# A change to a kernel

A Trainium2 kernel in Tile. Each change is traced through the code before it is run; then its result is given, and at the end why.

## The inputs

From the reference program:

~~~python
D_MODEL = 1024
BATCH = 1
SEQ = 2048
DEPTH = 1
GRID_W = 64
CTX_LEN = 256
N_MIXERS = 2
N_A_LAYERS = (DEPTH + N_MIXERS - 1) // N_MIXERS
N_B_LAYERS = DEPTH // N_MIXERS
EPS = 1e-6
HG_EXPAND = 128
HG_HEADS = D_MODEL // HG_EXPAND
HG_DK = HG_EXPAND
HG_DV = D_MODEL // HG_HEADS
HG_F = HG_HEADS * HG_DK
CHUNK = 64
D_RNN = D_MODEL
LRU_BLOCKS = 4
LRU_BW = D_RNN // LRU_BLOCKS
LRU_CONV_W = 4
LRU_C = 8.0
D_FF = 2816
FFN_CONV_W = 3
kernel_name = "hybrid_hgrn2_rglru_convffn_prefix_dit"
_drawn_inputs = setup_inputs
def setup_inputs(seed: int = 0) -> dict:
    key = jax.random.key(seed)
    ks = iter(jax.random.split(key, 32))
    nrm = lambda shape, s: jax.random.normal(next(ks), shape, jnp.float32) * s
    D = D_MODEL
    a0 = jax.random.uniform(next(ks), (N_B_LAYERS, 2, D_RNN), jnp.float32, 0.9, 0.999)
    sig = a0 ** (1.0 / LRU_C)
    lam = jnp.log(sig) - jnp.log1p(-sig)
    return {
        "x": nrm((BATCH, SEQ, D), 1.0),
        "c": nrm((BATCH, D), 1.0),
        "ctx": nrm((BATCH, CTX_LEN, D), 1.0),
        "c_ctx": nrm((D,), 1.0),
        "w_ada": nrm((DEPTH, D, 6 * D), D ** -0.5),
        "b_ada": nrm((DEPTH, 6 * D), 0.02),
        "norm_g": 1.0 + nrm((DEPTH, 2, D), 0.02),
        "hg_w_in": nrm((N_A_LAYERS, D, 5 * D), D ** -0.5),
        "hg_lb_logits": nrm((N_A_LAYERS + 1, 2, HG_F), 0.1),
        "hg_gnorm": 1.0 + nrm((N_A_LAYERS, HG_DV), 0.02),
        "hg_w_out": nrm((N_A_LAYERS, D, D), D ** -0.5),
        "lru_w_in": nrm((N_B_LAYERS, D, 2 * D_RNN), D ** -0.5),
        "lru_conv_w": nrm((N_B_LAYERS, LRU_CONV_W, D_RNN), LRU_CONV_W ** -0.5),
        "lru_conv_b": nrm((N_B_LAYERS, D_RNN), 0.02),
        "lru_wa": nrm((N_B_LAYERS, 2, LRU_BLOCKS, LRU_BW, LRU_BW), LRU_BW ** -0.5),
        "lru_ba": nrm((N_B_LAYERS, 2, D_RNN), 0.02),
        "lru_wx": nrm((N_B_LAYERS, 2, LRU_BLOCKS, LRU_BW, LRU_BW), LRU_BW ** -0.5),
        "lru_bx": nrm((N_B_LAYERS, 2, D_RNN), 0.02),
        "lru_lambda": lam,
        "lru_w_out": nrm((N_B_LAYERS, D_RNN, D), D_RNN ** -0.5),
        "ffn_w_up": nrm((DEPTH, D, 2 * D_FF), D ** -0.5),
        "ffn_conv_w": nrm((DEPTH, FFN_CONV_W, 2 * D_FF), FFN_CONV_W ** -0.5),
        "ffn_conv_b": nrm((DEPTH, 2 * D_FF), 0.02),
        "ffn_w_down": nrm((DEPTH, D_FF, D), D_FF ** -0.5),
        "final_g": 1.0 + nrm((D,), 0.02),
    }
def setup_inputs(seed=0):
    import zlib
    import numpy as np
    out = dict(_drawn_inputs(seed))
    spreads = {}
    factors = {'ctx': 8.0,
     'c_ctx': 6.804,
     'norm_g': 3.368,
     'hg_lb_logits': 8.0,
     'hg_gnorm': 4.748,
     'ffn_conv_b': 5.261,
     'final_g': 2.82}
    for name, (base, spread) in spreads.items():
        noise = np.random.default_rng([zlib.crc32(name.encode()), seed]).standard_normal(out[name].shape)
        drawn = base * np.exp(spread * noise) if base else spread * noise
        out[name] = __import__('jax').numpy.asarray(drawn.astype(out[name].dtype))
    for name, factor in factors.items():
        out[name] = (out[name] * factor).astype(out[name].dtype)
    return out
~~~

## The kernel

This version passes the check below. Parts that the changes do not touch are left out, as marked.

~~~python
import heapq
import numpy as np
from contextlib import ExitStack
import concourse.bass as bass
import concourse.tile as tile
import concourse.bacc as bacc
from concourse import mybir
from concourse.bass_utils import run_bass_kernel_spmd
F32 = mybir.dt.float32
F32R = mybir.dt.float32r
BF16 = mybir.dt.bfloat16
U32 = mybir.dt.uint32
AF = mybir.ActivationFunctionType
OP = mybir.AluOpType
AX = mybir.AxisListType
PSUM = bass.MemoryType.PSUM
DRAM = bass.MemoryType.DRAM
D = 1024
T = 2048
TC = 256
NH = 8
KT = 8
NT = T // 128
# ... lines 24 to 27 left out
HT = NT // 2
# ... lines 29 to 32 left out
UT = 4
NS = 4 * UT
SEG = 33
def body(ctx, tc, a, out):
    nc = tc.nc
    pe, act, dve, pool, sp = nc.tensor, nc.scalar, nc.vector, nc.gpsimd, nc.sync
    cst = ctx.enter_context(tc.tile_pool(name="cst", bufs=1))
    dr = ctx.enter_context(tc.tile_pool(name="dr", bufs=1, space=DRAM))
    m_rows = [dr.tile([1, D], F32, name=f"m_row{i}") for i in range(4)]
    stash = [dr.tile([128, 2, NH, 2, 128], F32, name=f"stash{i}") for i in range(NT)]
    lat_d = [dr.tile([128, D], F32, name=f"lat{i}") for i in range(NT)]
    vec = cst.tile([128, V_N], F32, name="vec")
    sp.dma_start(vec, a["vecs"])
# ... lines 46 to 53 left out
    def rms_scale(dst, ss, n, width):
        dve.tensor_scalar(dst, ss, 1.0 / width, EPS, OP.mult, OP.add)
        pool.tensor_tensor(dst, dst, mhalf[:, 0:n], OP.pow)
    def split(h, l, src):
        act.activation(h, src, AF.Copy)
        dve.tensor_tensor(l, src, h.bitcast(F32), OP.subtract)
# ... lines 60 to 64 left out
    decb = small("decb", (128, NH, NT))
    def pool_(stack, name, bufs=1, **kw):
        return stack.enter_context(tc.tile_pool(name=name, bufs=bufs, reuse_waits="tile", **kw))
    def is_late(h, t):
        return h == NH - 1 and t == NT - 1
    def normalize(xt, junk, stp, on_act=False):
        ss = stp.tile([128, 1], F32, name="ss", tag="ss", bufs=2)
        rs = stp.tile([128, 1], F32, name="rs", tag="rs", bufs=2)
        act.activation(junk, xt, AF.Square, accum_out=ss)
        rms_scale(rs, ss, 1, D)
        if on_act:
            act.activation(xt, xt, AF.Copy, scale=rs)
        else:
            dve.tensor_scalar(xt, xt, rs, None, OP.mult)
    def transpose_mod(xt, hm, g, psp, A, B, tag, bufs, on_act):
# ... lines 80 to 83 left out
        for j in range(4):
            k = g * 4 + j
            if on_act:
                act.activation(hm[:, k, :], tp[:, j, :], AF.Identity, bias=B[:, k:k + 1],
                               scale=A[:, k:k + 1])
            else:
                dve.tensor_scalar(hm[:, k, :], tp[:, j, :], A[:, k:k + 1], B[:, k:k + 1],
                                  OP.mult, OP.add)
    ch = ctx.enter_context(ExitStack())
    rawp = pool_(ch, "rawp", 2)
    hp = pool_(ch, "hp")
    Sf = hp.tile([128, NH, 128], F32, name="Sf", tag="Sf", bufs=1)
    Sb = hp.tile([128, NH, 128], F32, name="Sb", tag="Sb", bufs=1)
    late = Sf[:, 0:4]
    c1 = ctx.enter_context(ExitStack())
    wp = pool_(c1, "wp", 4)
    hq = pool_(c1, "hq")
    fix = pool_(c1, "fix")
    gp = pool_(c1, "gp", 2)
    xp = pool_(c1, "xp")
    def place(i, shape, dt, name):
        return hp.tile(shape, dt, name=name, tag=f"place{i}", bufs=1)
# ... lines 106 to 112 stand in the diff
        return tok[u, kh]
    def put_tok(hm, t, kh):
        src = hm[:, 4 * kh:4 * kh + 4]
        j = t % UT
        if t < 0:
            b = cxt[:, kh, t + 2]
            split(b[:, 0], b[:, 1], src)
        elif t < HT:
            b = block(t // UT, kh)[:, j]
            split(b[:, 0], b[:, 1], src)
        else:
            b = xp.tile([128, 2, 4, 128], F32R, name="stg", tag="stg", bufs=1)
            split(b[:, 0], b[:, 1], src)
            sp.dma_start(tok_d[t // UT - 2][kh][:, j], b.bitcast(F32))
    def x_tile(xt, t):
        src, r = (a["x"], t) if t >= 0 else (a["ctx"], t + 2)
        sp.dma_start(xt, src[r * 128:(r + 1) * 128])
    def load_w(h, ty):
        raw = rawp.tile([128, D], F32, name="raw", tag="raw")
        sp.dma_start(raw, a["w_in"][h, ty])
        w = wp.tile([128, 2, KT, 128], F32R, name="w", tag="w")
        split(w[:, 0], w[:, 1], raw.rearrange("p (k n) -> p k n", k=KT))
        return w
    def load_x(xt, t):
        x_tile(xt, t)
        junk = xp.tile([128, D], F32, name="junk", tag="stg", bufs=1)
        normalize(xt, junk, gp, on_act=True)
    HEAD0 = (2, 1, 3, 0)
    staged = {}
    with ExitStack() as c0:
# ... lines 143 to 146 left out
        mps = [p0s.tile([2, 512], F32, name=f"mps{n}") for n in range(4)]
        ada = [place(i, [128, 4, D], F32, "wada") for i in range(4)]
        def early_x(t):
            tag = ("ke", "ke", "kd", "qp", "qp", "qi", "qi")[t + 2]
            staged[t] = gp.tile([128, D], F32, name="x0", tag=tag, bufs=1 if tag == "kd" else 2)
            load_x(staged[t], t)
        for k in range(KT):
            for i in range(2):
                n = 2 * k + i
                wt = ada[n // 4][:, n % 4]
                (sp if i else act).dma_start(
                    wt, a["w_ada"][k * 128:(k + 1) * 128, i * D:(i + 1) * D])
                for n in range(2):
                    pe.matmul(mps[2 * i + n], silv[:, k, :], wt[:, n * 512:(n + 1) * 512],
                              start=k == 0, stop=k == KT - 1)
# ... lines 162 to 174 stand in the diff
            dve.tensor_tensor(A1[i], mt[:, 8:16, i], vec[:, V_BA + 8:V_BA + 16], OP.add)
            dve.scalar_tensor_tensor(A1[i], A1[i], 1.0, vec[:, V_NG:V_NG + 8], OP.add, OP.mult)
        hms = [xp.tile([128, KT, 128], F32, name="hm", tag="hm", bufs=1),
               xp.tile([128, KT, 128], F32, name="hm", tag="xt", bufs=1),
               gp.tile([128, KT, 128], F32, name="hm", tag="S", bufs=1)]
        for g in range(2):
            for j, hm in enumerate(hms):
                t = j - 2
                m = 0 if t >= 0 else 1
                transpose_mod(staged[t], hm, g, p0s, A1[m], B1[m], "tr", 3, (g + j) % 2)
                put_tok(hm, t, g)
        with tc.issue_after(ada_done.ins):
            head0.update({ty: load_w(0, ty) for ty in HEAD0[2:]})
# ... lines 188 to 194 stand in the diff
        dve.tensor_tensor(mx, l0, l1, OP.max)
        dve.tensor_tensor(e2[:, 0], l0, mx, OP.subtract)
        dve.tensor_tensor(e2[:, 1], l1, mx, OP.subtract)
        e2f = e2.rearrange("p a b -> p (a b)")
        pool.tensor_tensor(e2f, eb, e2f, OP.pow)
        dve.tensor_tensor(mx, e2[:, 0], e2[:, 1], OP.add)
        dve.reciprocal(mx, mx)
        dve.tensor_tensor(lb, e2[:, 0], mx, OP.mult)
        dve.tensor_tensor(oml, e2[:, 1], mx, OP.mult)
    def gate_row(g, i, bias_col, p=rawp):
        sp.dma_start(g, m_rows[i].to_broadcast([128, D]))
        b = p.tile([128, D], F32, name="raw", tag="raw")
        sp.dma_start(b, a["b_ada"][:, bias_col:bias_col + D].to_broadcast([128, D]))
        dve.tensor_tensor(g, g, b, OP.add)
    wos = {}
    def w_out_part(v, k):
        i = 2 * (k // 4) + (v == "l")
        if i not in wos:
            wos[i] = place(i, [128, 4, D], F32R, "wo")
        return wos[i][:, k % 4]
    def mixer_scan():
        ps = pool_(c1, "ps", space=PSUM)
# ... lines 217 to 221 left out
                               compare_op=OP.is_ge, fill=0.0, base=blk - 1, channel_multiplier=-1)
        mf, mb = [fix.tile([128, 1, 128], F32, name=n) for n in ("mf", "mb")]
        for m, s in ((mf, 1), (mb, -1)):
            pool.memset(m, 1.0)
            q = m[:, 0].rearrange("p (a b) -> p a b", b=32)
            in_block(m[:, 0].rearrange("p (a c) -> p a c", a=2), 64)
            pool.affine_select(out=q, in_=q, pattern=[[32 * s, 4], [s, 32]],
# ... lines 229 to 254 stand in the diff
            heapq.heappush(agenda, (when, len(asked), f))
            asked.append(when)
        asked = []
        def run(until):
            while agenda and agenda[0][0] <= until:
                heapq.heappop(agenda)[2]()
        def tick():
            clock[0] += 1
            run(clock[0])
        def acc(z, w, rs):
            for k in range(KT):
# ... lines 266 to 269 left out
                pe.matmul(z, w[:, 1, k], h, start=False, stop=k == KT - 1, skip_group_check=True)
                tick()
        def project(w, u):
            n = 2 if u is None else UT
            z = ps.tile([128, n, 128], F32, name="z", tag="pj", bufs=3)
            acc(z, w, [cxt[:, kh] if u is None else tok[u, kh] for kh in range(2)])
            return z
        def make_tok(t, xt=None):
            got = [xt]
            hms = []
            def load():
                got[0] = xp.tile([128, D], F32, name="xt", tag="xt", bufs=1)
                load_x(got[0], t)
            def put(g):
                if g == 0:
                    hms.append(xp.tile([128, KT, 128], F32, name="hm", tag="hm", bufs=1))
                transpose_mod(got[0], hms[0], g, ps, A1[0], B1[0], "tr", 1, g)
# ... lines 287 to 289 left out
        def gates(d, h, u, z):
# ... lines 291 to 294 left out
            j = (1 - d) * NH + h
            act.activation(F, F, AF.Identity, bias=lb[:, j:j + 1], scale=oml[:, j:j + 1])
        def swish(z, tag):
            x = gp.tile([128, UT, 128], F32, name=tag, tag=tag, bufs=2)
# ... lines 299 to 301 left out
        def factors(h, u, t0, q):
            nt = 2 if u is None else UT
            ns = 4 * nt
            F = Fs[1 if u is None else u][:, :, 0:ns]
            S = gp.tile([128, 2, NS, SEG], F32, name="S", tag="S", bufs=1)[:, :, 0:ns]
# ... lines 307 to 310 left out
            def mid(name, shape=(2, NS, 32), bufs=2):
                return gp.tile([128, *shape], F32, name=name, tag=name, bufs=bufs)
            ke = mid("ke")[:, :, 0:ns]
            dve.tensor_tensor(ke[:, 0], S[:, 0, :, 0:32], S[:, 0, :, 1:SEG], OP.subtract)
            dve.tensor_tensor(ke[:, 1, :, 31::-1], S[:, 1, :, 0:32], S[:, 1, :, 1:SEG],
# ... lines 316 to 318 left out
            sd = mid("sd", (2, UT))[:, :, 0:nt]
# ... lines 320 to 323 left out
            pool.tensor_tensor(sd, pre[:, :, :, 3], tot[:, :, :, 3], OP.mult)
# ... lines 325 to 328 left out
            def scaled(dst, src, w):
                w = w[..., None].to_broadcast(list(w.shape) + [32])
                dve.tensor_tensor(dst, src, w, OP.mult)
            if u is None:
                kd = mid("kd", bufs=1)[:, :, 0:ns]
                scaled(kd, ke, TBf[:, 0:4:3])
                return kd, sd
            pool.tensor_copy(decb[:, h, t0:t0 + nt], sd[:, 0])
# ... lines 337 to 343 left out
            rt = mid("rt", (2, NS))
            dve.reciprocal(rt, S[:, :, :, 32])
            qp = mid("qp")
            qv = q.rearrange("p j (c t) -> p (j c) t", t=32)
            dve.tensor_tensor(qp[:, 0], qv, F[:, 0, :, 1:SEG], OP.mult)
            dve.tensor_tensor(qp[:, 1], qv, F[:, 1, :, 32:0:-1], OP.mult)
            def seg(x):
                return x.rearrange("p (s g) t -> p s g t", g=4)
            qi = mid("qi")
            scaled(qi, qp, TBf[:, 1:3])
            qm, km = [mid(n, (UT, 4, 32)) for n in ("qm", "km")]
            scaled(qm[:, :, 0:2], seg(qp[:, 0])[:, :, 0:2], TX[:, 0, :, 0:2])
            scaled(qm[:, :, 2:4], seg(qp[:, 1])[:, :, 2:4], TX[:, 0, :, 2:4])
            scaled(km[:, :, 0:2], seg(ke[:, 1])[:, :, 0:2], TX[:, 1, :, 0:2])
            scaled(km[:, :, 2:4], seg(ke[:, 0])[:, :, 2:4], TX[:, 1, :, 2:4])
            def halves(x, first):
                c = x[:, 0, first]
                step, inner = (32, [1, 32]) if len(x.shape) > 3 else (1, [0, 32])
                return bass.AP(tensor=c.tensor, offset=c.offset,
                               ap=[list(c.ap[0]), [(NS + 1 - 2 * first) * step, 2],
                                   [2 * step, NS // 2], inner])
            dve.tensor_tensor(halves(qp, 1), halves(qp, 1), halves(rt, 1), OP.mult)
            kd = mid("kd", bufs=1)
            scaled(kd, ke, TBf[:, 0:4:3])
            dve.tensor_tensor(halves(ke, 0), halves(ke, 0), halves(rt, 0), OP.mult)
            return kd, sd, ke, qp, qi, qm, km
        def turned(kd, s0, n):
            tr = ps.tile([128, n, 2, 128], F32, name="tr", tag="tr")
# ... lines 372 to 378 stand in the diff
            vt = gp.tile([128, UT, 128], F32, name="vt", tag="vt", bufs=1)
            act.activation(vt[:, 0:n], z, AF.Copy)
            v = gp.tile([128, UT, 128], F32, name="v", tag="v", bufs=2)
            def turn():
                tr = ps.tile([128, n, 128], F32, name="tr", tag="tr")
                for i in range(n):
                    pe.transpose(tr[:, i], vt[:, i], ident)
                act.activation(v[:, 0:n], tr, AF.Copy)
            return v, turn
        def context_state(h, kd, sd, v):
            kt = turned(kd, 0, 2)
            kv = ps.tile([128, 2, 2, 128], F32, name="kv", tag="kv")
            for s in range(2):
                for d in range(2):
                    pe.matmul(kv[:, d, s], kt[:, s, d], v[:, s], start=True, stop=True)
            kb = gp.tile([128, 2, 128], F32, name="kb", tag="sk", bufs=2)
            act.activation(kb, kv[:, 0], AF.Copy)
            dve.tensor_copy(Sf[:, h], kv[:, 1, 0])
            dve.scalar_tensor_tensor(Sf[:, h], Sf[:, h], sd[:, 1, 1:2], kv[:, 1, 1],
                                     OP.mult, OP.add)
            dve.scalar_tensor_tensor(Sb[:, h], kb[:, 1], sd[:, 0, 0:1], kb[:, 0],
# ... lines 400 to 468 stand in the diff
                    pool.tensor_copy(late[:, 1], g[:, i])
                else:
                    sp.dma_start(stash[t0 + i][:, 1, h, 1], g[:, i])
        ones = small("ones", (128, 1))
        pool.memset(ones, 1.0)
        def ada_rest():
            for i in range(4):
                acc_ = xp.tile([128, D], F32, name="acc", tag="xt", bufs=1)
                c = (2 + i) * D
                for k in range(KT):
                    raw = rawp.tile([128, D], F32, name="raw", tag="raw")
                    sp.dma_start(raw, a["w_ada"][k * 128:(k + 1) * 128, c:c + D])
                    if k == 0:
                        dve.tensor_scalar(acc_, raw, sil[:, k:k + 1], None, OP.mult)
                    else:
                        dve.scalar_tensor_tensor(acc_, raw, sil[:, k:k + 1], acc_, OP.mult, OP.add)
                    if k < KT - 1:
                        yield
                row = rawp.tile([1, D], F32, name="row", tag="raw")
                for n in range(2):
                    z = ps.tile([1, 512], F32, name="z", tag="pj", bufs=3)
                    pe.matmul(z, ones, acc_[:, n * 512:(n + 1) * 512], start=True, stop=True)
                    act.activation(row[:, n * 512:(n + 1) * 512], z, AF.Copy)
                sp.dma_start(m_rows[i], row)
                yield
        g1s = []
        def gate1():
# ... lines 496 to 506 stand in the diff
            def weight(ty):
                if ty not in w:
                    w[ty] = load_w(h, ty)
                return w[ty]
            t0 = [HT * g, HT * g + UT]
            first = g == h == 0
            made, vs, qs = {}, {}, {}
            if g == 0:
                for d in range(2):
                    gates(d, h, None, project(weight(2 - d), None))
                ckd, csd = factors(h, None, None, None)
                cv, turn = values(project(weight(3), None), 2)
                at(clock[0] + 2, turn)
                at(clock[0] + 6, lambda: context_state(h, ckd, csd, cv))
            def gate(u):
                for d in range(2):
# ... lines 523 to 561 stand in the diff
                at(2 + 4 * (t - 1) + 2 * i, f)
        for t in range(5, 8):
            for i, f in enumerate(make_tok(t)):
                at(20 + 10 * (t - 5) + 3 * i, f)
        for g in range(2):
            for h in range(NH):
                if g == 0 and 2 <= h < 6:
                    for n in range(2):
                        for i, f in enumerate(make_tok(HT + 2 * (h - 2) + n)):
                            at(clock[0] + 8 + 44 * n + 8 * i, f)
                if g == 1 and h == 0:
                    for u in range(2):
                        for kh in range(2):
                            del tok[u, kh]
                            sp.dma_start(block(u, kh).bitcast(F32), tok_d[u][kh])
                if g == 1 and h < NH - 1:
# ... lines 578 to 588 stand in the diff
    sh2, sc2 = small("sh2"), small("sc2")
    def mrow_T(i):
        return m_rows[i].rearrange("o (k p) -> p (o k)", p=128)
    sp.dma_start(sh2, mrow_T(1))
    sp.dma_start(sc2, mrow_T(2))
    dve.tensor_tensor(B2, sh2, vec[:, V_BA + 24:V_BA + 32], OP.add)
    dve.tensor_tensor(A2, sc2, vec[:, V_BA + 32:V_BA + 40], OP.add)
    dve.scalar_tensor_tensor(A2, A2, 1.0, vec[:, V_NG + 8:V_NG + 16], OP.add, OP.mult)
# ... lines 597 to 619 left out
    def split_w(p, src, tag, bufs):
        w = p.tile([128, 2, 4, 128], F32R, name="w", tag=tag, bufs=bufs)
        split(w[:, 0], w[:, 1], src)
# ... lines 623 to 626 left out
    ogs2 = qp.tile([128, 2, NH, 2, 128], F32, name="og", tag="og", bufs=1)
    ghl2 = qp.tile([128, 2, 2, KT, 128], F32R, name="ghl", tag="ghl", bufs=1)
    kqs2 = qp.tile([128, 2, NH, 2, 128], F32, name="kq", tag="kq", bufs=1)
    raws = {}
    def raw_up(b):
        if not raws:
            raws["tile"] = qp.tile([128, 4, 2, 4, 128], F32, name="raw", tag="og", bufs=1)
# ... lines 634 to 636 left out
        sp.dma_start(r.rearrange("p i k n -> p (i k n)"), a["w_up"][b])
# ... lines 638 to 644 left out
    def load_rhs(half, n):
        if half == 0 or n not in EARLY:
            rhs[n] = rhs_tile(n)
            sp.dma_start(rhs[n].bitcast(F32), rhs_d[half][n])
    class Pair:
        def __init__(self, half, c):
            self.half, self.c, self.w = half, c, {}
        def load(self):
            self.raw = [raw_up(b) for b in (self.c, NFF + self.c)]
            self.src = {"A11": self.raw[0][:, 0], "A12": self.raw[0][:, 1]}
        def sums(self, eng, s1, s2):
            (a11, a12), (a21, a22) = [[r[:, i] for i in range(2)] for r in self.raw]
            eng.tensor_tensor(s1, a21, a22, OP.add)
            eng.tensor_tensor(s2, s1, a11, OP.subtract)
            self.src = {"A11": a11, "A12": a12, "A21": a21, "A22": a22, "S1": s1, "S2": s2}
        def sums_in_place(self):
# ... lines 661 to 663 left out
            act.activation(v["A11"], v["S1"], AF.Copy)
            self.src = {"S3": v["A21"], "S4": v["A12"], "S1": v["A11"], "A22": v["A22"]}
        def split(self, n, w=None):
            if n in self.w:
                return
            if n == "S3" and n not in self.src:
                s3 = self.src["A21"]
                pool.tensor_tensor(s3, self.src["A11"], s3, OP.subtract)
                self.src[n] = s3
            if n == "S4" and n not in self.src:
                s2 = self.src["S2"]
                pool.tensor_tensor(s2, self.src["A12"], s2, OP.subtract)
                self.src[n] = s2
            if w is None:
                w = wp.tile([128, 2, 4, 128], F32R, name="w", tag="w", bufs=RING)
            split(w[:, 0], w[:, 1], self.src[n])
            self.w[n] = w
    begun, behind = [], []
    first = [Pair(1, q) for q in range(2)]
    def mixer_out(c3):
        wn = pool_(c3, "wn", 2)
        wk = pool_(c3, "wk", 2)
        ps = pool_(c3, "ps2", 2, space=PSUM)
        def load_stash(i, t):
            ko = (kqs2, ogs2)[i][:, t % 2]
            n = NH
            if is_late(NH - 1, t):
                n = NH - 1
                act.activation(ko[:, n], late[:, 2 - 2 * i:4 - 2 * i], AF.Copy)
            sp.dma_start(ko[:, 0:n], stash[t][:, i, 0:n])
            return ko
        kqs, gts = {}, {}
        def heads(t, between=()):
            if t:
                kqs[t - 1] = load_stash(0, t - 1)
            kq, og = kqs.pop(t), gts.pop(t)
            between = list(between)
            ss = wk.tile([128, NH], F32, name="ss8", tag="ss8")
            rs = wk.tile([128, NH], F32, name="rs8", tag="rs8")
            q4s = [slice(q4 * 4, (q4 + 1) * 4) for q4 in range(2)]
            ois = []
            for hs in q4s:
                oi = ps.tile([128, 4, 128], F32, name="oi", tag="oi")
# ... lines 707 to 709 left out
                ois.append(oi)
            for hs, oi in zip(q4s, ois):
                o = og[:, hs, 0]
                dve.tensor_tensor(o, o, oi, OP.add)
                if between:
                    between.pop(0)()
                act.activation(oi, o, AF.Square)
            for h in range(NH):
                dve.scalar_tensor_tensor(Sb[:, h], Sb[:, h], decb[:, h, t:t + 1],
                                         kq[:, h, 0], OP.mult, OP.add)
            for hs, oi in zip(q4s, ois):
                dve.tensor_reduce(ss[:, hs], oi, AX.X, OP.add)
            if between:
                between.pop(0)()
            rms_scale(rs, ss, NH, 128)
            o = og[:, 0:4, 0]
            dve.tensor_tensor(o, o, rs[:, 0:4, None].to_broadcast([128, 4, 128]), OP.mult)
            for h in range(4, NH):
                act.activation(og[:, h, 0], og[:, h, 0], AF.Copy, scale=rs[:, h:h + 1])
            return og
        def heads_T(t, og):
            gh, gl = [ghl2[:, t % 2, i] for i in range(2)]
            for q4 in range(2):
                hs = slice(q4 * 4, (q4 + 1) * 4)
                tp = ps.tile([128, 4, 128], F32, name="tp", tag="tr", bufs=4)
                for j in range(4):
                    pe.transpose(tp[:, j], og[:, q4 * 4 + j, 0], ident)
                g = og[:, hs, 1]
                dve.tensor_tensor(g, tp, g, OP.mult)
                split(gh[:, hs], gl[:, hs], g)
            return gh, gl
        def residual(n, lat, gh, gl):
            cs = slice(n * 512, (n + 1) * 512)
            y = ps.tile([128, 512], F32, name="y", tag="y")
            for k in range(KT):
                pe.matmul(y, gh[:, k], w_out_part("h", k)[:, cs], start=k == 0, stop=False)
                pe.matmul(y, gh[:, k], w_out_part("l", k)[:, cs], start=False, stop=False)
                pe.matmul(y, gl[:, k], w_out_part("h", k)[:, cs], start=False, stop=k == KT - 1)
            dve.tensor_tensor(lat[:, cs], lat[:, cs], y, OP.add)
        def norm_steps(lat, xn):
# ... lines 750 to 752 left out
            return (lambda: rms_scale(rs, ss, 1, D),
# ... lines 754 to 756 left out
        def put(n, t, src):
            half, j = t // HT, t % HT // 2
            if half == 1 and n in EARLY:
                split(rhs[n][:, j, 0], rhs[n][:, j, 1], src)
                return
            if t:
                w = split_w(rawp, src, "raw", 2)
                (sp if t > 1 else act).dma_start(rhs_d[half][n][:, j], w.bitcast(F32))
                return
            w = last_put.pop(0)
            split(w[:, 0], w[:, 1], src)
            act.dma_start(rhs_d[half][n][:, j], w.bitcast(F32))
        def norm2(t, xn, on_act=True):
            hm = wn.tile([128, KT, 128], F32, name="hm", tag="hm", bufs=3)
            for g in range(2):
                transpose_mod(xn, hm, g, ps, A2, B2, "tr", 4, on_act)
            a, b = hm[:, 0:4], hm[:, 4:8]
            if t % 2:
# ... lines 775 to 778 left out
                odd.append(hm)
                return
            hm1 = odd.pop()
# ... lines 782 to 790 left out
        kqs[NT - 1] = load_stash(0, NT - 1)
        gts[NT - 1] = load_stash(1, NT - 1)
        og = heads(NT - 1)
        gts[NT - 2] = load_stash(1, NT - 2)
        gs = [heads_T(NT - 1, og)]
        ogs = [heads(NT - 2)]
        gts[NT - 3] = load_stash(1, NT - 3)
        sp.dma_start(conv[:, 0:V_CN], a["conv"])
        prev = None
        def load_lat(t):
            lat = wn.tile([128, D], F32, name="lat", tag="lat")
            sp.dma_start(lat, a["x"][t * 128:(t + 1) * 128])
            return lat
        next_lat = load_lat(NT - 1)
        for t in range(NT - 1, -1, -1):
            lat = next_lat
            steps = ()
# ... lines 808 to 813 stand in the diff
                for f in steps:
                    f()
            if t:
# ... lines 817 to 823 stand in the diff
            if t == 1:
                load_rhs(1, "T2")
                for p in first:
                    p.load()
            if t == 0:
                for q, p in enumerate(first):
                    p.split("A11", hp.tile([128, 2, 4, 128], F32R, name="w", tag=("Sf", "Sb")[q],
# ... lines 831 to 837 left out
            sp.dma_start(lat_d[t], lat)
            prev = lat
        xn = wn.tile([128, D], F32, name="xn", tag="xn", bufs=1)
# ... lines 841 to 845 left out
        for q, p in enumerate(first):
            p.split("A12", pl[0][:, q])
        for q, p in enumerate(first):
            p.sums(dve, *[pl[1][:, q, i].bitcast(F32) for i in range(2)])
        for q, p in enumerate(first):
            p.split("S2", pl[0][:, 2 + q])
        al = []
        for q, p in enumerate(first):
            z = ps.tile([128, HJ, 128], F32, name="z", tag="y")
            acc_mm(z, p.w.pop("A11"), rhs["B11"], True)
            u2 = h2p.tile([128, HJ, 128], F32, name="u2", tag="u2", bufs=2)
            act.activation(u2, z, AF.Copy)
            al.append((z, u2))
        for q, p in enumerate(first):
            z, u2 = al[q]
            acc_mm(z, p.w.pop("A12"), rhs["B21"], False)
            ug = u_tile(h2p, "g")
            act.activation(cols(ug, 0), z, AF.Copy)
            begun.append((u2, ug))
            if q == 0:
                behind.append(tc.cur_priority)
                norm2(0, xn)
        for q, p in enumerate(first):
            u2, _ = begun[q]
            z = ps.tile([128, HJ, 128], F32, name="z", tag="oi")
            acc_mm(z, p.w.pop("S2"), rhs["T2"], True)
            dve.tensor_tensor(u2, u2, z, OP.add)
# ... lines 873 to 877 left out
    fa, fr, fp = [ctx.enter_context(ExitStack()) for _ in range(3)]
    rp = pool_(fr, "rp", side="right")
    wk = pool_(fa, "wka", 2)
    ps = pool_(fp, "psa", 2, space=PSUM)
# ... lines 882 to 884 left out
    class Middle:
# ... lines 886 to 898 left out
        def tap(self, i, k):
# ... lines 900 to 907 left out
            else:
                r = self.r[i][:, n]
                dve.scalar_tensor_tensor(r, x, cw, r, OP.mult, OP.add)
                if i == 0 and k == 2:
                    act.activation(r, r, AF.Silu)
        def out(self):
# ... lines 914 to 920 left out
            sp.dma_start(m1[:, j0:j0 + HJ], vt[:, 1])
            if self.p.half:
                sp.dma_start(m0[:, j0, 1:], v[:, 1:128])
                sp.dma_start(m0[:, j0 + 1:j0 + HJ], vt[:, 0, 1:])
            else:
                sp.dma_start(m0[:, 0:HJ], vt[:, 0])
                sp.dma_start(m0[:, HJ, 0:1], v[:, HALF:HALF + 1])
# ... lines 928 to 933 left out
    for half in (1, 0):
        for s in range(NFF // 2):
            pairs = [Pair(half, 2 * s + q) for q in range(2)]
            order = RIGHT
            if half == 1 and s == 0:
                pairs = first
                order = ("T1", "B22", "T3", "T4")
            todo += [(half, s, n, q, pairs) for n in order for q in range(2)]
    lefts, rights = {}, {}
    def b_block(i, j, c, raw):
        r = (i * NC + c) * 128
        sp.dma_start(raw, a["w_down"][r:r + 128, j * 512:(j + 1) * 512])
        return raw
    def a_block(i, k, c, raw):
        sp.dma_start(raw, m_d[i][k][:, c].rearrange("p j n -> p (j n)"))
        return raw
    def right_split(s, src):
        w = wp.tile([128, 2, 512], F32R, name="wd", tag="w", bufs=RING)
        split(w[:, 0], w[:, 1], src)
# ... lines 953 to 961 left out
    def down_begin(i):
# ... lines 963 to 966 left out
        if i == 6:
            for c in range(2):
                first_raw.append(a_block(0, 0, c, raw_down()))
# ... lines 970 to 975 left out
        if 12 <= i:
            split(*lefts[i - 12], first_raw[i - 8])
# ... lines 978 to 981 left out
    for q, (u2, ug) in enumerate(begun):
        u2s[q], ugs[q] = u2, ug
    def prepare(g):
        if g >= len(todo):
            return
        half, s, n, q, pairs = todo[g]
        for p in pairs[:q + 1]:
            if id(p) not in loaded:
                loaded.add(id(p))
                p.load()
                p.sums(pool, *[wk.tile([128, 4, 128], F32, name=n, tag=n) for n in ("s1", "s2")])
        pairs[q].split(LEFT[n])
# ... lines 994 to 997 left out
    with tc.high_priority(offset=tc.cur_priority - behind[0]):
# ... lines 999 to 1002 left out
    for g, (half, s, n, q, pairs) in enumerate(todo):
        prepare(g + LOOK)
        if pending:
            pending.pop(0)()
        w, r = pairs[q].w.pop(LEFT[n]), rhs[n]
        if n == "B11":
            z = bank["a", q] = ps.tile([128, HJ, 128], F32, name="za", tag="za")
            acc_mm(z, w, r, True)
            u2s[q] = h2p.tile([128, HJ, 128], F32, name="u2", tag="u2", bufs=2)
            act.activation(u2s[q], z, AF.Copy)
        elif n == "T2":
            z = ps.tile([128, HJ, 128], F32, name="zb", tag="zb")
            acc_mm(z, w, r, True)
            dve.tensor_tensor(u2s[q], u2s[q], z, OP.add)
        elif n == "T1":
            z = bank["d", q] = ps.tile([128, HJ, 128], F32, name="zd", tag="zd")
# ... lines 1019 to 1049 left out
    ps = pool_(fb, "psb", 8, space=PSUM)
# ... lines 1051 to 1061 left out
    st = {}
# ... lines 1063 to 1094 left out
    def load_right(s):
# ... lines 1096 to 1101 left out
        raw = []
# ... lines 1103 to 1138 left out
    def finish(t, vs):
        ss = wk.tile([128, 1], F32, name="ssf", tag="ssf", bufs=2)
        rs = wk.tile([128, 1], F32, name="rsf", tag="rsf", bufs=2)
        dve.tensor_tensor(ss, sums[:, 0, t:t + 1], sums[:, 1, t:t + 1], OP.add)
        rms_scale(rs, ss, 1, D)
        for i, v in enumerate(vs):
            cs = slice(i * 512, (i + 1) * 512)
            dve.scalar_tensor_tensor(v, v, rs, st["fg"][:, cs], OP.mult, OP.mult)
            sp.dma_start(out[t * 128:(t + 1) * 128, cs], v)
# ... lines 1148 to 1194 left out
    S = V = None
    for s in range(N):
        ph, c = divmod(s, NC)
        if s == 4:
# ... lines 1199 to 1202 left out
            S = wk.tile([128, NC, HT, 128], F32, name="S")
# ... lines 1204 to 1217 left out
        for _ in range(4):
# ... lines 1219 to 1272 left out
~~~

## The check

Each version is built for the chip and then run in the instruction-level simulator with its race detector on. The run must end, and the outputs must be finite and agree with the reference within bounds. A version can fail by a data race, a semaphore race, a deadlock, NaN or inf, wrong values, a read of memory that it has not written, or a refusal by the build. The simulator fills memory that was never written with NaN and refuses most reads of bytes that still belong to an earlier tile. Tile gives a tile its slot at its first write; tiles of one tag take their slots in the order in which the code first writes them, while other ready work may be reordered; a deadlock over slots is found when the kernel is built.

## Change 1, to the kernel above

~~~diff
--- before.py
+++ after.py
@@ -106,7 +106,7 @@
     TOK = [128, UT, 2, 4, 128]
     tok = {}
     tok_d = [[dr.tile(TOK, F32, name=f"tok{u}{kh}") for kh in range(2)] for u in range(2)]
-    cxt = hq.tile([128, 2, 2, 2, 4, 128], F32R, name="cxt")
+    cxt = hq.tile([128, 2, 2, 2, 4, 128], F32R, name="cxt", tag="cxt", bufs=1)
     def block(u, kh):
         if (u, kh) not in tok:
             tok[u, kh] = place(2 * u + kh, TOK, F32R, "tok")
@@ -162,13 +162,12 @@
             if 3 <= k < 6:
                 early_x(k - 5)
         head0 = {ty: load_w(0, ty) for ty in HEAD0[:2]}
-        m2 = [rawp.tile([2, 2, 512], F32, name="m2", tag="raw") for _ in range(2)]
+        m2 = [gp.tile([2, 512], F32, name="m2", tag="qg"[n // 2], bufs=2) for n in range(4)]
         for n in range(4):
-            ada_done = act.activation(m2[n // 2][:, n % 2], mps[n], AF.Copy)
-        m2f = [m.rearrange("p a b -> p (a b)") for m in m2]
+            ada_done = act.activation(m2[n], mps[n], AF.Copy)
         mt = p0s.tile([128, 16, 2], F32, name="mt")
         for j in range(16):
-            pe.transpose(mt[:, j, :], m2f[j // 8][:, j % 8 * 128:(j % 8 + 1) * 128],
+            pe.transpose(mt[:, j, :], m2[j // 4][:, j % 4 * 128:(j % 4 + 1) * 128],
                          ident[0:2, 0:2])
         for i in (1, 0):
             dve.tensor_tensor(B1[i], mt[:, 0:8, i], vec[:, V_BA:V_BA + 8], OP.add)
@@ -188,7 +187,7 @@
         for t in range(1, 5):
             early_x(t)
         l0, l1 = vec[:, V_LB:V_LB + 16], vec[:, V_LB + 16:V_LB + 32]
-        lbw = gp.tile([128, 2, 128], F32, name="lbw", tag="so", bufs=2)
+        lbw = gp.tile([128, 2, 128], F32, name="lbw", tag="so", bufs=1)
         mx, eb = lbw[:, 0, 0:16], lbw[:, 0, 16:48]
         e2 = lbw[:, 1, 0:32].rearrange("p (a b) -> p a b", a=2)
         pool.memset(eb, float(np.e))
@@ -229,26 +228,23 @@
                                compare_op=OP.is_ge, fill=0.0, base=0, channel_multiplier=-s)
         for i in range(2):
             pool.memset(mb[64 * i:64 * i + 64, 0, 64 - 64 * i:128 - 64 * i], 1.0)
-        mfu, mbu = [m.bitcast(U32).to_broadcast([128, 2, 128]) for m in (mf, mb)]
-        scs = [ps.tile([128, 2, 2, 128], F32, name=f"sc{i}", tag=f"sc{i}", bufs=1)
-               for i in range(2)]
+        masks = [m.bitcast(U32).to_broadcast([128, UT, 128]) for m in (mb, mf)]
+        scs = [ps.tile([128, UT, 128], F32, name=f"sc{d}", tag=f"sc{d}", bufs=1)
+               for d in range(2)]
         for sc in scs:
             dve.memset(sc, 0.0)
         d1 = fix.tile([128, NS, SEG], BF16, name="d1")
         pool.memset(d1, 0.0)
         pool.memset(d1[:, :, 0:1], 1.0)
         Fs = [fix.tile([128, 2, NS, SEG], F32, name=f"F{i}") for i in range(2)]
-        ABs = [[fix.tile([128, 2, 128], F32, name=f"AB{i}{d}") for d in range(2)]
-               for i in range(2)]
+        ABs = [fix.tile([128, UT, 128], F32, name=f"AB{d}") for d in range(2)]
         TBs = [fix.tile([128, 4, UT, 4], F32, name=f"TB{i}") for i in range(2)]
         TXs = [fix.tile([128, 2, UT, 4], F32, name=f"TX{i}") for i in range(2)]
         for i in range(2):
             pool.memset(Fs[i], 1.0)
             pool.memset(TBs[i], 1.0)
             pool.memset(TXs[i], 1.0)
-            for d in range(2):
-                pool.memset(ABs[i][d], 0.0)
-        count = {"A": 0}
+            pool.memset(ABs[i], 0.0)
         clock = [0]
         agenda = []
         def at(when, f):
@@ -372,7 +368,7 @@
             for i in range(n):
                 for d in range(2):
                     pe.transpose(tr[:, i, d], kd[:, d, 4 * (s0 + i):4 * (s0 + i) + 4], ident)
-            kt = gp.tile([128, 2, 2, 128], F32, name="kt", tag="kt", bufs=2)
+            kt = gp.tile([128, 2, 2, 128], F32, name="kt", tag="kt", bufs=1)
             act.activation(kt[:, 0:n], tr, AF.Copy)
             return kt
         def values(z, n):
@@ -400,69 +396,75 @@
                                      OP.mult, OP.add)
         def unit_steps(h, t0, made):
             kd, sd, ke, qp, qi, qm, km = made
-            kts, ats = {}, {}
-            def scores(p):
-                kts[p] = turned(kd, 2 * p, 2)
-                n = count["A"] % 2
-                count["A"] += 1
-                sc = scs[n]
-                def score(i, d, k, kc, q, qc):
-                    pe.matmul(sc[32 * kc:32 * kc + 32, i, d, 32 * qc.start:32 * qc.stop], k, q,
+            kts, states, vs = [], [], []
+            at_ = gp.tile([128, UT, 128], F32, name="at", tag="at", bufs=1)
+            q_ = act if h == NH - 1 and t0 == NT - UT else sp
+            def scores():
+                def score(d, s, k, kc, q, qc):
+                    pe.matmul(scs[d][32 * kc:32 * kc + 32, s, 32 * qc.start:32 * qc.stop], k, q,
                               start=True, stop=True, skip_group_check=True)
-                for i in range(2):
-                    s = 2 * p + i
+                kts.append(turned(kd, 0, 2))
+                for s in range(UT):
                     for j in range(4):
                         qc = slice(2 - j // 2 * 2, 4 - j // 2 * 2)
-                        score(i, 0, km[:, s, j], j, qm[:, s, qc], qc)
+                        score(0, s, km[:, s, j], j, qm[:, s, qc], qc)
                     for d in range(2):
                         for j in range(4):
                             qc = slice(j // 2 * 2, j // 2 * 2 + 2) if j % 2 == 1 - d \
                                 else slice(j, j + 1)
-                            score(i, d, ke[:, d, 4 * s + j], j,
+                            score(d, s, ke[:, d, 4 * s + j], j,
                                   qp[:, d, 4 * s + qc.start:4 * s + qc.stop], qc)
-                at_ = gp.tile([128, 2, 128], F32, name="at", tag="at", bufs=2)
-                af, ab = ABs[n]
-                dve.copy_predicated(af, mbu, sc[:, :, 0])
-                dve.copy_predicated(ab, mfu, sc[:, :, 1])
-                dve.tensor_tensor(at_, af, ab, OP.add)
-                ats[p] = at_
-            def outputs(p, v):
-                kt, at_ = kts[p], ats[p]
+                kts.append(turned(kd, 2, 2))
+                for d in range(2):
+                    dve.copy_predicated(ABs[d], masks[d], scs[d])
+                dve.tensor_tensor(at_, *ABs, OP.add)
+            def stepped(p):
+                if p == 0:
+                    states.append(gp.tile([128, UT - 1, 128], F32, name="states", tag="states",
+                                          bufs=1))
+                kt, v = kts[p], vs[0]
+                st = [Sf[:, h]] + [states[0][:, i] for i in range(UT - 1)] + [Sf[:, h]]
                 kv = ps.tile([128, 2, 2, 128], F32, name="kv", tag="kv")
-                o = ps.tile([128, 2, 128], F32, name="o", tag="o")
-                s0 = 2 * p
                 for d in (1, 0):
                     for i in range(2):
-                        pe.matmul(kv[:, d, i], kt[:, i, d], v[:, s0 + i], start=True, stop=True)
+                        pe.matmul(kv[:, d, i], kt[:, i, d], v[:, 2 * p + i], start=True, stop=True)
                 for i in range(2):
-                    s = s0 + i
-                    inner = qi[:, 1, 4 * s:4 * s + 4]
-                    pairs = [(inner, Sf[:, h]), (at_[:, i], v[:, s])]
-                    for n, (l, r) in enumerate(pairs[::-1] if i else pairs):
-                        pe.matmul(o[:, i], l, r, start=n == 0, stop=n == 1)
-                    dve.scalar_tensor_tensor(Sf[:, h], Sf[:, h], sd[:, 1, s:s + 1], kv[:, 1, i],
+                    s = 2 * p + i
+                    dve.scalar_tensor_tensor(st[s + 1], st[s], sd[:, 1, s:s + 1], kv[:, 1, i],
                                              OP.mult, OP.add)
-                so = gp.tile([128, 2, 128], F32, name="so", tag="so", bufs=2)
                 sk = gp.tile([128, 2, 128], F32, name="sk", tag="sk", bufs=2)
-                last = is_late(h, t0 + s0 + 1)
-                n = 1 if last else 2
-                act.activation(so[:, 0:n], o[:, 0:n], AF.Copy)
+                n = 2
+                if is_late(h, t0 + 2 * p + 1):
+                    n = 1
+                    act.activation(late[:, 2], kv[:, 0, 1], AF.Copy)
+                    pool.tensor_copy(late[:, 3],
+                                     qi[:, 0, 4 * UT - 4:].rearrange("p g t -> p (g t)"))
                 act.activation(sk[:, 0:n], kv[:, 0, 0:n], AF.Copy)
-                if last:
-                    act.activation(late[:, 0], o[:, 1], AF.Copy)
-                    act.activation(late[:, 2], kv[:, 0, 1], AF.Copy)
-                    s = s0 + 1
-                    pool.tensor_copy(late[:, 3],
-                                     qi[:, 0, 4 * s:4 * s + 4].rearrange("p g t -> p (g t)"))
-                q_ = act if h == NH - 1 and t0 + s0 > NT - 5 else sp
                 for i in range(n):
-                    s, t = s0 + i, t0 + s0 + i
-                    q_.dma_start(stash[t][:, 1, h, 0], so[:, i])
+                    s, t = 2 * p + i, t0 + 2 * p + i
                     q_.dma_start(stash[t][:, 0, h, 0], sk[:, i])
                     sp.dma_start(stash[t][:, 0, h, 1],
                                  qi[:, 0, 4 * s:4 * s + 4].rearrange("p g t -> p (g t)"))
-            return ([lambda p=p: scores(p) for p in range(2)],
-                    [lambda v, p=p: outputs(p, v) for p in range(2)])
+            def outputs(p):
+                v = vs[0]
+                st = [Sf[:, h]] + [states[0][:, i] for i in range(UT - 1)]
+                o = ps.tile([128, 2, 128], F32, name="o", tag="o")
+                for i in range(2):
+                    s = 2 * p + i
+                    pe.matmul(o[:, i], qi[:, 1, 4 * s:4 * s + 4], st[s], start=True, stop=False)
+                    pe.matmul(o[:, i], at_[:, s], v[:, s], start=False, stop=True)
+                so = gp.tile([128, 2, 128], F32, name="so", tag="so", bufs=1)
+                n = 2
+                if is_late(h, t0 + 2 * p + 1):
+                    n = 1
+                    act.activation(late[:, 0], o[:, 1], AF.Copy)
+                act.activation(so[:, 0:n], o[:, 0:n], AF.Copy)
+                for i in range(n):
+                    q_.dma_start(stash[t0 + 2 * p + i][:, 1, h, 0], so[:, i])
+            def second():
+                outputs(0)
+                stepped(1)
+            return scores, (vs.append, lambda: stepped(0), second, lambda: outputs(1))
         def keep_gate(h, t0, g):
             for i in range(UT):
                 if is_late(h, t0 + i):
@@ -496,11 +498,18 @@
             g1 = xp.tile([128, D], F32, name="g1", tag="xt", bufs=1)
             gate_row(g1, 0, 2 * D)
             g1s.append(g1)
+        wraw = []
         def out_weight(k):
-            raw = rawp.tile([128, D], F32, name="raw", tag="raw")
+            if k < 4:
+                raw = rawp.tile([128, D], F32, name="raw", tag="raw")
+            else:
+                if not wraw:
+                    wraw.append(hq.tile([128, 4, D], F32, name="wraw", tag="cxt", bufs=1))
+                raw = wraw[0][:, k - 4]
             sp.dma_start(raw, a["w_out"][k * 128:(k + 1) * 128, :])
             dve.scalar_tensor_tensor(raw, raw, vec[:, V_GN:V_GN + 1], g1s[0], OP.mult, OP.mult)
-            split(w_out_part("h", k), w_out_part("l", k), raw)
+            if k < 4:
+                split(w_out_part("h", k), w_out_part("l", k), raw)
         rest = ada_rest()
         def head(g, h):
             w = head0 if g == h == 0 else {}
@@ -523,39 +532,43 @@
                     gates(d, h, u, project(weight(2 - d), u))
             def query(u, after):
                 q = swish(project(weight(0), u), "q")
-                made[u] = unit_steps(h, t0[u], factors(h, u, t0[u], q))
-                for f, dt in zip(made[u][0], after):
+                scores, made[u] = unit_steps(h, t0[u], factors(h, u, t0[u], q))
+                at(clock[0] + after, scores)
+            def value(u, after):
+                v, turn = values(project(weight(3), u), UT)
+                made[u][0](v)
+                at(clock[0] + 2, turn)
+                if after:
+                    finish(u, after)
+            def finish(u, after):
+                for f, dt in zip(made[u][1:], after):
                     at(clock[0] + dt, f)
-            def value(u, after):
-                vs[u], turn = values(project(weight(3), u), UT)
-                at(clock[0] + 2, turn)
-                for f, dt in zip(made[u][1], after):
-                    at(clock[0] + dt, lambda f=f, v=vs[u]: f(v))
             def out_gate(u):
                 keep_gate(h, t0[u], swish(project(weight(4), u), "g"))
             if first:
                 gate(0)
-                query(0, (24, 40))
-                vs[0], turn = values(project(weight(3), 0), UT)
-                at(clock[0] + 2, turn)
+                query(0, 24)
+                value(0, ())
                 gate(1)
-                for f, dt in zip(made[0][1], (10, 16)):
-                    at(clock[0] + dt, lambda f=f, v=vs[0]: f(v))
-                query(1, (22, 30))
-                value(1, (26, 32))
+                finish(0, (10, 14, 18))
+                query(1, 18)
+                value(1, (16, 20, 24))
                 out_gate(0)
                 out_gate(1)
                 return
             gate(0)
-            query(0, (20, 28))
+            query(0, 16)
             gate(1)
-            query(1, (22, 28))
-            value(0, (6, 10))
-            out_gate(0)
+            query(1, 14)
+            value(0, (5, 9, 13))
             if g == 1 and h == NH - 1:
+                value(1, (9, 13, 17))
+                out_gate(0)
                 for k in range(4):
                     at(clock[0] + 2 * k, lambda k=k: out_weight(k))
-            value(1, (10, 16))
+            else:
+                out_gate(0)
+                value(1, (5, 9, 13))
             out_gate(1)
         for t in range(1, 5):
             for i, f in enumerate(make_tok(t, staged[t])):
@@ -578,11 +591,13 @@
                     for i in range(5):
                         at(clock[0] + 4 + 16 * i, lambda: next(rest, None))
                 if g == 1 and h == NH - 1:
-                    at(clock[0] + 20, gate1)
+                    at(clock[0] + 4, gate1)
+                    for k in range(4, KT):
+                        at(clock[0] + 4 * k, lambda k=k: out_weight(k))
                 head(g, h)
+        run(1 << 30)
         for k in range(4, KT):
-            out_weight(k)
-        run(1 << 30)
+            split(w_out_part("h", k), w_out_part("l", k), wraw[0][:, k - 4])
     mixer_scan()
     c1.close()
     A2, B2 = small("A2"), small("B2")
@@ -808,6 +823,8 @@
             if prev is not None:
                 xn = wn.tile([128, D], F32, name="xn", tag="xn", bufs=1)
                 steps = norm_steps(prev, xn)
+            if t and t < NT - 1:
+                gs.append(heads_T(t - 1, ogs.pop(0)))
             if t > 1:
                 ogs.append(heads(t - 2, steps))
             else:
@@ -817,7 +834,7 @@
                 next_lat = load_lat(t - 1)
             g = gs.pop(0)
             residual(0, lat, *g)
-            if ogs:
+            if t == NT - 1:
                 gs.append(heads_T(t - 1, ogs.pop(0)))
             if t > 2:
                 gts[t - 3] = load_stash(1, t - 3)
~~~

### Trace

**Step 1. Hunks.**
- `cxt` gets tag "cxt", bufs=1, in `hq`.
- `m2`: two `rawp` tiles become four `gp` tiles [2,512], tags "q" and "g".
- `lbw`: tag "so" goes to bufs=1.
- `scs` becomes one PSUM tile per direction, [128,4,128]. `ABs` becomes one per direction. `masks` is (mb, mf) and `count` goes.
- `kt`: tag "kt" goes from bufs=2 to bufs=1.
- `unit_steps`: one `scores` for four chunks, then `stepped(0)`, `second`, `outputs(1)`. New tag "states"; "at" and "so" have bufs=1.
- `out_weight`: k>=4 goes through `wraw`, tag "cxt", and its split moves to the end.
- `head`: new agenda times. `gate1` moves to +4.
- `mixer_out`: `heads_T(t-1)` moves ahead of `heads(t-2)`.

**Step 2. cxt and wraw.** `cxt` holds 2·2·2·4·128·4 = 16384 bytes per partition; `wraw` holds 4·1024·4 = 16384. The last read of `cxt` is `project(..., None)`, under `if g == 0`. `wraw` is first written at g=1, h=7. All readers come earlier in the code, so the slot comes free.

**Step 3. m2.** `mps[2*i+n]` holds columns 1024i+512n, so `mps[j//4]` at offset `j%4*128` is column block j: j=0 gives tile 0 offset 0, j=7 gives tile 1 offset 384, j=15 gives tile 3 offset 384. Each tile is 2048 bytes, as `swish` tiles of these tags are, and each tag gets two tiles for bufs=2. The values match.

**Step 4. PSUM.** Each `scs[d]` is 4·128·4 = 2048 bytes, one bank. Banks are pj 3, tr 1, kv 1, o 1, sc0, sc1, which makes 8. The old code paired `mbu` with direction 0 and `mfu` with direction 1; `masks` = (mb, mf) keeps that. Score matmuls all have `start=True` and nothing accumulates in those banks. In `o`, group i=0 ends before i=1 starts, so the second start's bank-wide clearing of bits (the Trainium skill, PSUM page) finds no open group.

**Step 5. Space.** "kt" drops 2048 bytes, "so" drops 1024, "at" goes from 2·1024 to 1·2048, "states" adds 1536, and `ABs` stays at 4096. Growth is negative.

**Step 6. Does one "kt" slot suffice?** `scores` contains `kts.append(turned(kd, 0, 2))` and, after the score matmuls, `kts.append(turned(kd, 2, 2))`. Each call makes a new `kt` whose first write is `act.activation(kt[:, 0:n], tr, AF.Copy)`. Call them K1 and K2. K1 is read in `stepped(0)`: `pe.matmul(kv[:, d, i], kt[:, i, d], v[:, 2 * p + i], ...)`. With bufs=1, K2's copy cannot take its slot before that read is done. The scheduler may reorder ready work, so this alone is a delay if `stepped(0)` needs nothing held behind K2. That question is open.

**Step 7. What is held behind K2.** `turned` takes `tr = ps.tile([128, n, 2, 128], ..., tag="tr")` without bufs, from `ps = pool_(c1, "ps", space=PSUM)`, whose default is bufs=1; `transpose_mod` is also called with "tr", 1. So there is one "tr" slot. The second `tr` (T2) is filled by PE and stays live until K2's copy has read it. The next "tr" tile waits for T2.

`values` returns `turn`, which takes another `tr` and fills v by `act.activation(v[:, 0:n], tr, AF.Copy)`. Call this tile T3. `stepped(0)` multiplies by that v.

**Step 8. Order in an ordinary head, g=1, h=0, clock from 0.** Each project makes 8 ticks.
- `gate(0)`: 0 to 16.
- `query(0, 16)`: to 24, scores set for 40.
- `gate(1)`: to 40, where the agenda runs scores(0): T1, K1, T2, K2.
- `query(1, 14)`: to 48, its scores set for 62.
- `value(0, (5, 9, 13))`: to 56, turn set for 58, `stepped(0)` for 61.

T3 is therefore written in the code after T2. First writes of one tag keep code order, so T3 cannot overtake T2.

**Step 9. The cycle.**
- K2's copy waits for K1's release.
- K1's release waits for the kv matmuls of `stepped(0)`.
- Those matmuls wait for v, hence for T3.
- T3 waits for T2's release.
- T2's release waits for K2's copy.

No reordering opens this. "v" has two buffers, but v's contents still have to pass through "tr".

**Step 10. Does the first head escape?** With G the end of `gate(0)`: query ends at G+8, scores are due at G+32, value ends at G+16 and turn is at G+18. There T3 precedes T1, so v is ready and K2 only waits for `stepped(0)` at G+42. Head g=0, h=1 takes the general path, after the context part: from the end of `gate(0)`, query ends at +8, scores run at +24, value ends at +40 and turn is at +42. The order of step 8 recurs, so the cycle first stands at h=1.

**Step 11. Old version for contrast.** The old bufs=2 let K1 and K2 live together: T2 was copied out, "tr" came free, and T3 followed.

**Step 12. Remaining places.** In the last head, `out_weight(0..3)` is queued after `out_gate(0)`, the last reader of `tok[0, kh]`; the splits for k>=4 come after `run(1 << 30)`, past all reads of `tok[1, kh]`. `rest` needs 32 calls; heads 0 to 5 give 30 and head 6 the others, all before `gate1`. In `mixer_out`, at t=14 `ogs` holds the tile for 13 and `gs` the one for 14; `heads_T(13)` writes parity 1 of `ghl2` while the residual reads parity 0. At t=1, `heads(0)` was appended at t=2. These close. Some residual lines are left out and carry no weight here.

**Step 13. Weighing.** One fault is found: a slot cycle between "kt" (one buffer) and "tr" (one buffer), certain in every ordinary head and independent of timing. Slot allocation happens at build, ahead of any value comparison. The forecast is a deadlock that the build reports.

Verdict before the run: it deadlocks (chance of passing: 3 in 100).

### Result

The version deadlocked.

~~~text
DeadlockException: Deadlock detected!
Tile wraw_11338 (needed by I-11339, InstDMACopy from kernel.py::509) is waiting for a slot of tag 'cxt' of pool 'hq' (bufs=1); all of that tag's slots are held by cxt_138.
Tile xt_2391 (needed by I-2392, InstDMACopy from kernel.py::129) is waiting for a slot of tag 'xt' (without tag= or offset=, a tile's tag is its name) of pool 'xp' (bufs=1); all of that tag's slots are held by xt_2112.
Tile kt_1716 (needed by I-1717, InstActivation from kernel.py::372) is waiting for a slot of tag 'kt' (without tag= or offset=, a tile's tag is its name) of pool 'gp' (bufs=1); all of that tag's slots are held by kt_1661.
Tile tr_1830 (needed by I-1831, InstMatmult from kernel.py::381) is waiting for a slot of tag 'tr' (without tag= or offset=, a tile's tag is its name) of pool 'ps' (bufs=1); all of that tag's slots are held by tr_1711.
Tile at_1789 (needed by I-1926, InstTensorTensor from kernel.py::420) is waiting for a slot of tag 'at' (without tag= or offset=, a tile's tag is its name) of pool 'gp' (bufs=1); all of that tag's slots are held by at_1603.
Tile vt_1996 (needed by I-1997, InstActivation from kernel.py::376) is waiting for a slot of tag 'vt' (without tag= or offset=, a tile's tag is its name) of pool 'gp' (bufs=1); all of that tag's slots are held by vt_1815.
Tile sd_2175 (needed by I-2179, InstTensorTensor from kernel.py::320) is waiting for a slot of tag 'sd' (without tag= or offset=, a tile's tag is its name) of pool 'gp' (bufs=2); all of that tag's slots are held by sd_1571, sd_1757.
Tile kd_2183 (needed by I-2184, InstTensorTensor from kernel.py::327) is waiting for a slot of tag 'kd' (without tag= or offset=, a tile's tag is its name) of pool 'gp' (bufs=1); all of that tag's slots are held by kd_1786.
Tile S_2339 (needed by I-2340, InstTensorScalarPtr from kernel.py::305) is waiting for a slot of tag 'S' (without tag= or offset=, a tile's tag is its name) of pool 'gp' (bufs=1); all of that tag's slots are held by S_2169.
[cut]
~~~

## Trying a fix

Step 9 found it: kt_1716 (line 372) waits for kt_1661, and tr_1830 (line 381) for tr_1711. The second `turned` in `scores` must follow the kv matmuls that release the single "kt". `stepped(0)` provides that place; `second` would come after the next `scores`.

~~~diff
--- before.py
+++ after.py
@@ -415,5 +415,4 @@
                             score(d, s, ke[:, d, 4 * s + j], j,
                                   qp[:, d, 4 * s + qc.start:4 * s + qc.stop], qc)
-                kts.append(turned(kd, 2, 2))
                 for d in range(2):
                     dve.copy_predicated(ABs[d], masks[d], scs[d])
@@ -429,4 +428,6 @@
                     for i in range(2):
                         pe.matmul(kv[:, d, i], kt[:, i, d], v[:, 2 * p + i], start=True, stop=True)
+                if p == 0:
+                    kts.append(turned(kd, 2, 2))
                 for i in range(2):
                     s = 2 * p + i
~~~

In an ordinary head the "tr" order becomes scores at 40, turn at 58, stepped at 61, next scores at 62. The second copy follows the reads of the first, and `second` at 65 releases it without taking "tr". No tile is added. The single "kd" now lives until 61, yet its successor is first needed at 62. A hidden fault in left-out lines or in later hunks remains the main risk. Chance of passing: 83 in 100.

The patched version passed the check.

The run confirms that the moved `turned` opens the ring; nothing ran on a chip. The patch cures the fault for the check and keeps the single "kt" slot, but the second turn's copy still waits for the kv matmuls, and the next "kd" write, which stands at 48 in the code, now waits for that turn's transposes. "must follow" is too strict for the code order: in the first head `turn` comes before `scores`, and there one slot was enough with the second `turned` inside `scores`. `bufs=2` for "kt" is another way, its space untested. "would come after the next `scores`" fails in the first head: `second` G+46, `scores` G+58.

## Why change 1 failed

Tiles of one tag are first written in code order, and a slot passes on only after its holder's last read. So where a tag has one slot, the first tile's last reader must not need a slot that the second tile's source takes earlier in the code and holds until the second tile is written. Before the change each `scores(p)` made one `kt`, and the tag had two slots.

On a chip. The build stops while the instructions are being ordered, so no program exists and nothing reaches a chip.

The trace in hindsight. The verdict was right, and step 9 decided it, resting on step 7's single "tr" slot and step 8's order. The recount agrees: eight ticks per project, 16384 bytes for `cxt`, eight PSUM banks, 32 `rest` calls.

The result settles the question left open in step 6. The printed order at_1603, kt_1661, kt_1716, at_1789, vt_1815, tr_1830 is that of an ordinary head and not of the first, as step 10 says. That it is h=1 is likely; the message names no head. The code that step 12 found clean stands unaltered in the patched version, which passed.

To carry over. When a change makes more tiles of a tag, ahead of the first one's last read in the code, than the tag has slots, follow what that last reader still needs, and check whether any of it must pass through a tag whose slots stay held until the waiting tile is written.
